# A change to a kernel

A Trainium2 kernel in raw Bass. Each change is traced through the code before it is run; then its result is given, and at the end why.

## The inputs

From the reference program:

~~~python
D_MODEL = 1024
BATCH = 1
SEQ = 256
DEPTH = 1
D_MIX = D_MODEL
D_CONV = D_MIX // 2
CONV_GROUPS = 8
D_GLA = D_MIX - D_CONV
GLA_HEADS = 4
HEAD_V = D_GLA // GLA_HEADS
HEAD_K = HEAD_V // 2
D_GLA_K = GLA_HEADS * HEAD_K
GATE_RANK = 16
GATE_NORMALIZER = 16.0
CHUNK = 64
D_FF = 2816
CONV_WIDTH = 3
EPS = 1e-6
SPLIT_SIZES = (D_CONV, D_CONV, D_CONV,
               D_GLA_K, D_GLA_K, D_GLA, D_GLA,
               GATE_RANK, GATE_RANK)
D_IN = sum(SPLIT_SIZES)
DEPTH_2 = 2
HEAD_DIM = 64
N_HEADS_TOTAL = D_MODEL // HEAD_DIM
N_HEADS_FOX = N_HEADS_TOTAL // 2
N_HEADS_SB = N_HEADS_TOTAL - N_HEADS_FOX
N_HEADS_SWA = N_HEADS_TOTAL
N_KV_SWA = max(1, N_HEADS_SWA // 8)
WINDOW = 128
Q_BLOCK = 128
ROPE_THETA = 500000.0
ROPE_DIM = HEAD_DIM // 4
D_FF_2 = ((8 * D_MODEL // 3 + 127) // 128) * 128
N_EXPERTS = 8
TOP_K = 2
D_FF_EXPERT = 7 * D_MODEL // 2
D_PLE = 256
LN_EPS = 1e-5
N_EVEN = (DEPTH_2 + 1) // 2
N_ODD = DEPTH_2 // 2
DEEPNORM_ALPHA = (2.0 * DEPTH_2) ** 0.25
def setup_inputs(seed=0):
    out = dict(first_inputs(seed))
    for name, value in second_inputs(seed + 1).items():
        if name != "x":
            out[name + "_2"] = value
    return out
def setup_inputs(seed=0):
    import zlib
    import numpy as np
    out = dict(_drawn_inputs(seed))
    spreads = {}
    factors = {'gate_bias_fwd': 3.655, 'gate_bias_bwd': 3.135, 'c_sinks_2': 7.821, 'router_b_2': 6.476}
    for name, (base, spread) in spreads.items():
        noise = np.random.default_rng([zlib.crc32(name.encode()), seed]).standard_normal(out[name].shape)
        drawn = base * np.exp(spread * noise) if base else spread * noise
        out[name] = jnp.asarray(drawn.astype(out[name].dtype))
    for name, factor in factors.items():
        out[name] = (out[name] * factor).astype(out[name].dtype)
    return out
~~~

## The kernel

This version passes the check below. Parts that the changes do not touch are left out, as marked.

~~~python
from contextlib import ExitStack
import concourse.bass as bass
from concourse import mybir
ALU = mybir.AluOpType
ACT = mybir.ActivationFunctionType
F32 = mybir.dt.float32
F32R = mybir.dt.float32r
I32 = mybir.dt.int32
U32 = mybir.dt.uint32
AX_X = mybir.AxisListType.X
P = 128
SEQ, D = 256, 1024
NT = SEQ // P
KD = D // P
NB = 512
RING = 4
# ... lines 17 to 26 left out
DH = 64
# ... lines 28 to 36 left out
N_EXP, D_EXP, D_PLE = 8, 3584, 256
KE = D_EXP // P
ITEMS = N_EXP + 3
ALPHA = 4.0 ** 0.25
SB_SETS = 3
# ... lines 42 to 47 stand in the diff
    def wide(m, k, n0, n):
        step = min(k, CHUNK // n) if n < NB else CHUNK // NB
        return (n0, n, [(k0, min(step, k - k0), m) for k0 in range(0, k, step)])
    def project(m, k, n):
        return [wide(m, k, n0, min(NB, n - n0)) for n0 in range(0, n, NB)]
    def gated(m):
        out = []
        for n0 in range(0, D_FF, NB):
            n = min(NB, D_FF - n0)
            out += [wide(m, KD, n0, n), wide(m, KD, D_FF + n0, n)]
        return out
    def ple(i):
        return [wide(w["ple_proj"][i], D_PLE // P, n0, NB) for n0 in range(0, D, NB)] + \
# ... lines 61 to 71 left out
MOE_PAIRS = D_EXP // NB
MOE_DOWN = [4] * 6 + [2, 2]
MOE_UP_CHUNKS = MOE_PAIRS * 4
MOE_CHUNKS = MOE_UP_CHUNKS + 2 * len(MOE_DOWN)
def build(nc, a, out, upto="end"):
# ... lines 77 to 86 left out
    live = set(N_STREAM[:stop])
# ... lines 88 to 94 left out
    N_STATIC = c
    width = {cc + i: n * nk for bl in phase.values() for _, cc, _, n, ps in bl for i, (_, nk, _) in enumerate(ps)}
    LOOPS = {"w_in": (3, 2 * NB), "ab_in": (3, 2 * NB), "w_up": (5, NB), "ffn_up": (5, NB)}
    with ExitStack() as ctx:
# ... lines 99 to 108 left out
        def sb(name, shape, dt=F32):
            t = at(name, shape, dt, free[0])
            free[0] += nbytes(shape)
            return t
        def layout(first, *specs):
            made = []
            for name, shape, dt in specs:
                made.append(at(name, shape, dt, first))
                first += nbytes(shape)
            return made
        sems = {}
        def S(name):
            if name not in sems:
                sems[name] = ctx.enter_context(nc.semaphore(name))
            return sems[name]
# ... lines 124 to 129 left out
        ident = sb("ident", [P, P])
        ones = sb("ones", [P, P])
        tri_incl = sb("tri_incl", [P, P])
        tri_excl = sb("tri_excl", [P, P])
        neg_from = sb("neg_from", [P, P])
        neg_ones = sb("neg_ones", [P, P])
        tri_fwd = sb("tri_fwd", [P, P])
        tri_bwd = sb("tri_bwd", [P, P])
        slot_row = sb("slot_row", [P, P])
        head_gain = sb("head_gain", [P, HEAD_V])
        rb_row = sb("rb_row", [P, N_EXP])
        stat = sb("stat", [P, 16])
        bn = sb("bn", [P, NT, 2, 6])
# ... lines 143 to 148 stand in the diff
        (junk,) = layout(at_xt, ("junk", [P, NT, D], F32))
        (p0, logd, tmp0, cum, e1, e2, e3, qk0, conv_w, gate_w, dec, ss8) = layout(
            at_phase, ("p0", [P, NT, D_IN], F32), ("logd", [P, NT, NB], F32), ("tmp0", [P, NT, NB], F32),
            ("cum", [P, 4, SEQ], F32), ("e1", [P, 4, SEQ], F32), ("e2", [P, 4, SEQ], F32),
            ("e3", [P, 4, SEQ], F32), ("qk0", [P, 4, SEQ], F32), ("conv_w", [P, 3, D_HALF], F32),
            ("gate_w", [2 * RANK + 1, 2 * N_GK], F32), ("dec", [P, 4, 4], F32), ("ss8", [P, 3, 8], F32))
        o_logd = at_phase + nbytes([P, NT, D_IN])
        (kout, st, lrt) = layout(
            o_logd, ("kout", [P, NT, NB], F32),
            ("st", [P, 2, 2, 2 * NT, P], F32),
            ("lrt", [2 * RANK + 1, SEQ], F32))
        (state, q_half) = layout(
            at_xt, ("state", [P, 4, 4, HEAD_V], F32), ("q_half", [P, 2, 4, SEQ], F32))
# ... lines 162 to 164 left out
        (p1, qk1, pt, stick, mask_fox, neg_head, ct, fbias, lf, cq, smx, mask_sb, keep_sb) = layout(
            at_phase, ("p1", [P, NT, AB_IN], F32), ("qk1", [P, 8, SEQ], F32), ("pt", [P, 2, SCW], F32),
# ... lines 167 to 170 left out
        (s_all,) = layout(at_xt, ("s_all", [P, N_AB, SCW], F32))
        (p2, qk2, pt2, mask_swa, kdup, rope, rtmp, smx2, sink, s_more) = layout(
            at_phase, ("p2", [P, NT, SWA_IN], F32), ("qk2", [P, 10, SEQ], F32), ("pt2", [P, 2, SCW], F32),
            ("mask_swa", [P, SCW], F32), ("kdup", [P, NT, N_KV, 2, DH], F32),
            ("rope", [P, 2, NT, ROPE_HALF], F32), ("rtmp", [P, 4, NT, 18 * ROPE_HALF], F32),
            ("smx2", [P, 2, 6, NT, 8], F32), ("sink", [P, N_SWA], F32), ("s_more", [P, N_AB, SCW], F32))
        (pn, ppt_hi, ppt_lo) = layout(
# ... lines 178 to 190 stand in the diff
        def sb_bank(g, u):
            return psum[:, (4, 6, 0)[g % SB_SETS] + u, :]
# ... lines 193 to 199 left out
        N_BEFORE_MOE = chunk0.get("moe", N_STATIC)
        R_ITEM = MOE_CHUNKS // RING
# ... lines 202 to 236 left out
        def _(sp):
            for t in range(NT):
                sp.dma_start(x[:, t, :], a["x"][0, t * P:(t + 1) * P, :]).then_inc(S(f"x_landed{t}"), 16)
            def load(k, r, src, nk, n):
                sp.wait_ge(S("lo_ready"), k + 1 + RING * r)
                sp.dma_start(w_raw[:, k % RING, 0:nk * n].rearrange("p (k n) -> p k n", n=n), src)\
                  .then_inc(S(f"w_landed{k % RING}"), 16)
            def loads(name, r0=0):
                def body(blocks, r):
                    for _, cc, n0, n, ps in blocks:
                        for i, (k0, nk, m) in enumerate(ps):
                            load(cc + i, r + r0, m[k0 * P:(k0 + nk) * P, sl(ncol(name, n0, r), n)]
                                 .rearrange("(k p) n -> p k n", p=P), nk, n)
                split_loop(sp, name, body)
# ... lines 251 to 264 stand in the diff
                            load(k, r, moe_down[bass.ds(e, 1), k0 * P:(k0 + nk) * P, n0:n0 + NB]
# ... lines 266 to 278 stand in the diff
            for q in range(2):
                sp.wait_ge(S("ple_added"), 3 + q)
                sp.dma_start(out[0, :, q * NB:(q + 1) * NB].rearrange("(t p) n -> p t n", p=P), x[:, :, q * NB:(q + 1) * NB])\
                  .then_inc(S("out_landed"), 16)
            sp.wait_ge(S("out_landed"), 32)
        def kv_place(g, c_):
            order = [[(0, 0), (1, 0), (0, 2), (1, 2), (2, 2), (3, 2)], [(0, 1), (1, 1), (2, 3), (3, 3), (2, 1), (3, 1)]]
            i = order[c_ % 2].index((g, c_))
            return scr[:, 2 * (c_ % 2) + i // 4, (i % 4) * P:(i % 4 + 1) * P]
# ... lines 288 to 291 left out
        def _(pool):
            def one(ins):
                pool.drain()
            def gain_row(i):
# ... lines 296 to 298 left out
                pool.dma_start(gain[:, i % 2, :], a[g][l:l + 1, :].broadcast_to([P, D]))\
                    .then_inc(S(f"gain_landed{i % 2}"), 16)
            def keep(t, pattern, first, per_row, fill=0.0, op=ALU.is_ge):
                one(pool.affine_select(out=t, in_=t, pattern=pattern, compare_op=op, fill=fill, base=first,
# ... lines 303 to 308 stand in the diff
                               base=0, channel_multiplier=1).then_inc(S("ident_ready"), 1)
            pool.dma_start(conv_w[:], a["conv_a"].broadcast_to([P, 3, D_HALF])).then_inc(S("conv_w_landed"), 16)
            pool.dma_start(head_gain[:], a["gla_head_norm"].broadcast_to([P, HEAD_V])).then_inc(S("head_gain_landed"), 16)
            pool.dma_start(rb_row[:], a["router_b_2"].broadcast_to([P, N_EXP])).then_inc(S("rb_landed"), 16)
# ... lines 313 to 316 left out
            pool.iota(slot_row[:], pattern=[[1, P]], base=0, channel_multiplier=0,
                      allow_small_or_imprecise_dtypes=True)
            one(None)
            for src, r, cc in (("gate_up_fwd", 0, 0), ("gate_up_bwd", RANK, N_GK)):
                pool.dma_start(gate_w[r:r + RANK, cc:cc + N_GK], a[src][0]).then_inc(S("gate_w_landed"), 16)
            for src, cc in (("gate_bias_fwd", 0), ("gate_bias_bwd", N_GK)):
                pool.dma_start(gate_w[2 * RANK:2 * RANK + 1, cc:cc + N_GK], a[src]).then_inc(S("gate_w_landed"), 16)
# ... lines 324 to 339 left out
            for dst, src in ((gv[1:P, :, :], gc[0:P - 1, :, :]), (gv[0:1, 1:2, :], gc[P - 1:P, 0:1, :]),
                             (ya[0:P - 1, :, :], gc[1:P, :, :]), (ya[P - 1:P, 0:1, :], gc[0:1, 1:2, :])):
                pool.dma_start(dst, src).then_inc(S("shift_landed"), 16)
# ... lines 343 to 349 left out
            pool.tensor_tensor(ya, ya, p0[:, :, C_GB:C_GB + D_HALF], ALU.mult).then_inc(S("ya_ready"), 1)
            if "w_up" in live:
                pool.wait_ge(S("t_source"), 2 * NT)
                pool.dma_start(cw_rows[:], a["conv_ffn"][0].rearrange("j (k p) -> k j p", p=P)).then_inc(S("cw_landed"), 16)
                pool.dma_start(rw[:], a["router_w_2"][0].rearrange("(k p) e -> p k e", p=P)).then_inc(S("rw_landed"), 16)
# ... lines 355 to 358 left out
            if "ab_in" in live:
# ... lines 360 to 362 left out
                pool.dma_start(fbias[:], a["ab_b_f_2"].broadcast_to([P, N_AB])).then_inc(S("fbias_landed"), 16)
# ... lines 364 to 377 left out
            if "qkv" in live:
# ... lines 379 to 384 left out
                pool.dma_start(sink[:], a["c_sinks_2"].broadcast_to([P, N_SWA])).then_inc(S("sink_landed"), 16)
                one(pool.memset(mask_swa[:], 0.0))
                keep(mask_swa[:, 0:P], [[-1, P]], 0, 1, NEG)
                keep(mask_swa[:, P:SCW], [[-1, SEQ]], P, 1, NEG)
                keep(mask_swa[:, P:SCW], [[1, SEQ]], -1, -1, NEG)
                pool.drain().then_inc(S("swa_mask_ready"), 1)
# ... lines 391 to 396 stand in the diff
            for s in range(2):
                act.sem_inc(S(f"acc_free{s}"), 1)
            def copy(o, i, func=ACT.Copy, **kw):
                return act.activation(o, i, func, **kw)
# ... lines 401 to 411 left out
            def operand(m):
                for j in range(4):
                    act.wait_ge(S("t_ready"), 4 * m + j + 1)
                    copy(xt_hi[:, 4 * (j % 2):4 * (j % 2) + 4, (j // 2) * P:(j // 2 + 1) * P],
                         scr[:, j, :].rearrange("p (k n) -> p k n", n=P)).then_inc(S("xt_hi_ready"), 1)
# ... lines 417 to 452 left out
            copy(lrt[0:2 * RANK, :], scr[0:2 * RANK, 0, 0:SEQ])\
                .then_inc(S("lrt_ready"), 1)
            act.wait_ge(S("gate_pre"), 1)
            log_sigmoid_tail(tmp0[:], scr[:, 2:4, :]).then_inc(S("gate_ln"), 1)
            evacuate("w_in", p0)
            act.wait_ge(S("qk_t"), 1)
            copy(qk0[:, 0:2, :], scr[:, 1, :].rearrange("p (f n) -> p f n", n=SEQ), scale=HEAD_K ** -0.5)
# ... lines 460 to 465 stand in the diff
            act.wait_ge(S("q_in"), 1)
            act.wait_ge(S("q_half_zero"), 1)
            for par in range(2):
                v = lambda t: t.rearrange("p g (c q n) -> p (g c) q n", q=2, n=GLA_CHUNK)[:, :, par, :]
                i = copy(v(q_half[:, par]), v(e1[:]))
            i.then_inc(S("q_half_ready"), 1)
            for t in range(NT):
                act.wait_ge(S("kout_t"), t + 1)
                copy(kout[:, t, :], scr[:, 3 * t, :]).then_inc(S("kout_ready"), 1)
# ... lines 475 to 478 left out
            copy(e2[:], psum[:, 0:4, 0:SEQ], ACT.Square).then_inc(S("o_sq"), 1)
# ... lines 480 to 484 left out
            def up_conv(blocks, r):
                (bg, cg, n0, n, _), (bv, cv, _, _, _) = blocks
                j, nc_ = n0 // NB, n // P
                end = cv + (cv - cg)
# ... lines 489 to 504 left out
                wait_used(act, end)
# ... lines 506 to 526 left out
            if "ab_in" in live:
# ... lines 528 to 531 left out
                for g in range(2):
                    for tile in range(4):
                        act.wait_ge(S("ab_t"), 4 * g + tile + 1)
                        copy(qk1[:, 2 * tile:2 * tile + 2, :], scr[:, tile, :].rearrange("p (f n) -> p f n", n=SEQ),
                             scale=DH ** -0.5 if tile < 2 else 1.0).then_inc(S("qk1_ready"), 1)
# ... lines 537 to 540 left out
                def sb_weights(g):
                    act.wait_ge(S("sb_masked"), g + 1)
                    a_ = stick[:, g % SB_SETS]
                    copy(a_, a_, ACT.Exp).then_inc(S("sb_a"), 1)
# ... lines 545 to 567 left out
            def round_p(i):
                act.wait_ge(S("p_t"), i + 1)
                copy(ppt_hi[:], scr[:, 3, :].rearrange("p (k n) -> p k n", n=SEQ)).then_inc(S("ppt_hi_ready"), 1)
# ... lines 571 to 594 left out
            if "qkv" in live:
                operand(7)
                evacuate("qkv", p2)
                for j in range(3):
                    act.wait_ge(S("swa_t"), j + 1)
                    nb = 4 if j < 2 else 2
                    if j < 2:
                        copy(qk2[:, 4 * j:4 * j + 4, :], scr[:, 2 * (j % 2):2 * (j % 2) + 2, :]
                             .rearrange("p b (f n) -> p (b f) n", n=SEQ), scale=DH ** -0.5)\
                            .then_inc(S("qk2_ready"), 1)
                    else:
                        copy(qk2[:, 8:10, :], scr[:, 0, :].rearrange("p (f n) -> p f n", n=SEQ))\
# ... lines 607 to 611 left out
                pace("c_out")
                root(6)
# ... lines 614 to 626 stand in the diff
                    wait_used(act, c0 + 4 * j + 2, r)
                    if j:
                        act.wait_ge(S("mh_ready"), MOE_PAIRS * i + j)
                    copy(mg[:], psum[:, 2 * (j % 2), :], ACT.Silu).then_inc(S("mg_ready"), 1)
                    rounds(4 * j + 4, 4 * j + 6, r)
                    if j:
                        act.wait_ge(S("mh_t"), MOE_PAIRS * i + j)
                        copy(mh_hi[:, 4 * j - 4:4 * j, :], psum[:, 6 + (j - 1) % 2, :].rearrange("p (k n) -> p k n", n=P))\
                            .then_inc(S("mh_hi_ready"), 1)
                    rounds(4 * j + 6, 4 * j + 8, r)
                j = MOE_PAIRS
                act.wait_ge(S("mh_t"), MOE_PAIRS * i + j)
# ... lines 639 to 666 stand in the diff
                me.chunk += RING
                ple(1, 10, n_items * R_ITEM)
        @block.vector
        def _(dve):
            me = Place()
            dve.sem_inc(S("lo_ready"), RING)
            TT, STT, TS = dve.tensor_tensor, dve.scalar_tensor_tensor, dve.tensor_scalar
            def split_chunk(k, r, n):
                dve.wait_ge(S("hi_ready"), k + 1 + RING * r)
                TT(w_lo[:, k % RING, 0:n], w_raw[:, k % RING, 0:n], w_hi[:, k % RING, 0:n].bitcast(F32), ALU.subtract)\
# ... lines 677 to 698 left out
            def rms_before(n, i):
# ... lines 700 to 705 left out
                dve.sem_inc(S("gain_used"), 1)
            def rms_after(n, i, name, done):
# ... lines 708 to 720 left out
                dve.sem_inc(S("gain_used"), 1)
# ... lines 722 to 728 left out
            def follow_add(name):
                for bb, cc, n0, n, ps in phase[name]:
# ... lines 731 to 733 left out
                    dve.sem_inc(S(f"acc_free{bb % 2}"), 1)
            def layer_norm(n, i, src=x):
# ... lines 736 to 747 left out
                dve.sem_inc(S("gain_used"), 2)
# ... lines 749 to 758 left out
            STT(logd[:], scr[:, 2:4, :], 0.0, tmp0[:], ALU.min, ALU.subtract).then_inc(S("logd_ready"), 1)
# ... lines 760 to 791 left out
            for step in range(3):
                for g in range(4):
                    src, dst = (step, step + 1) if g < 2 else (3 - step, 2 - step)
# ... lines 795 to 800 left out
            dve.sem_inc(S("state_ready"), 1)
            dve.sem_inc(S("e2_free"), 1)
# ... lines 803 to 810 left out
            TS(ss8[:, 0, :], ss8[:, 2, :], 1.0 / HEAD_V, RMS_EPS, ALU.mult, ALU.add).then_inc(S("o_ms"), 1)
# ... lines 812 to 830 left out
            def up_conv(blocks, r):
                (bg, cg, n0, n, _), (bv, cv, _, _, _) = blocks
                j, nc_ = n0 // NB, n // P
                def outer_taps(h, u, bb):
# ... lines 835 to 841 left out
                    dve.sem_inc(S(f"acc_free{bb % 2}"), 1)
                round_to(cv + 2)
                outer_taps(0, ug, bg)
                dve.sem_inc(S("gate_conv"), 1)
# ... lines 846 to 851 left out
            def split_h(q, j, nc_):
                dve.wait_ge(S("ht_hi_ready"), q + 1)
                o = (slice(None), slice(4 * j, 4 * j + nc_))
                TT(ht_lo[o], uv[:, 0:nc_, :], ht_hi[o].bitcast(F32), ALU.subtract).then_inc(S("ht_ready"), 1)
# ... lines 856 to 902 left out
            if "ab_in" in live:
# ... lines 904 to 944 left out
                dve.sem_inc(S("t_source"), NT)
# ... lines 946 to 949 left out
            def up_gated(blocks, r):
# ... lines 951 to 956 left out
                TT(uv[:, 0:nc_, :], ug[:, 0:nc_, :], acc_tall(bv % 2, nc_), ALU.mult).then_inc(S(f"acc_free{bv % 2}"), 1)
                dve.drain().then_inc(S("h_ready"), 1)
                split_h(KP + j, j, nc_)
            def split_p(i):
                dve.wait_ge(S("ppt_hi_ready"), i + 1)
                TT(ppt_lo[:], scr[:, 3, :].rearrange("p (k n) -> p k n", n=SEQ), ppt_hi[:].bitcast(F32), ALU.subtract)\
                    .then_inc(S("ppt_ready"), 1)
# ... lines 964 to 982 left out
            if "ple0" in live:
                ple(0, 6)
                dve.sem_inc(S("ple_x"), 1)
            if "qkv" in live:
                dve.sem_inc(S("t_source"), NT)
# ... lines 988 to 1012 left out
                dve.sem_inc(S("t_source"), NT)
            if "c_out" in live:
                operand(8)
                follow_add("c_out")
                layer_norm(6, 8)
# ... lines 1018 to 1034 stand in the diff
                    splits(4 * j + 4, 4 * j + 6, r)
                    if j:
                        lo_h(i, j - 1)
                    dve.wait_ge(S("mg_ready"), MOE_PAIRS * i + j + 1)
                    wait_used(dve, c0 + 4 * j + 4, r)
                    if j >= 2:
# ... lines 1041 to 1088 stand in the diff
                splits(0, 2, 0)
                TT(logits, scr[:, 0, 0:NT * N_EXP].rearrange("p (t e) -> p t e", e=N_EXP),
                   rb_row[:].unsqueeze(1).broadcast_to([P, NT, N_EXP]), ALU.add)
                dve.drain()
                for t in range(NT):
                    dve.max(top8[:, t, :], logits[:, t, :])
                dve.drain()
                TT(gap.unsqueeze(2), top8[:, :, 1:2], top8[:, :, 0:1], ALU.subtract)
                for t in range(NT):
                    dve.max_index(route_u[:, t, :], top8[:, t, :], logits[:, t, :])
                dve.drain().then_inc(S("top_gap"), 1)
                dve.tensor_copy(idxf, route_u[:])
                dve.drain()
                for k, hot in ((0, hot1), (1, hot2)):
                    TT(hot, eid8.unsqueeze(1).broadcast_to([P, NT, N_EXP]), idxf[:, :, k:k + 1].broadcast_to([P, NT, N_EXP]),
                       ALU.is_equal)
# ... lines 1105 to 1155 stand in the diff
                        item(i)
# ... lines 1157 to 1162 stand in the diff
            if "ple1" in live:
                r = n_items * R_ITEM
                me.chunk += RING
                ple(1, 10, r)
        @block.tensor
        def _(pe):
            pe.sem_inc(S("w_used"), RING)
# ... lines 1170 to 1212 left out
            def turn(o, i):
                return pe.transpose(o, i, ident[:])
# ... lines 1215 to 1438 left out
            if "qkv" in live:
# ... lines 1440 to 1442 left out
                for j in range(3):
                    if j == 2:
                        pe.wait_ge(S("qk2_ready"), 1)
                    for f in range(4 if j < 2 else 2):
                        for t in range(NT):
                            src = p2[:, t, (4 * j + f) * P:(4 * j + f + 1) * P] if j < 2 else \
                                kdup[:, t, f, :, :].rearrange("p u n -> p (u n)")
                            o = (f % 2) * SEQ + t * P
                            i = turn(scr[:, (2 * j if j < 2 else 0) + f // 2, o:o + P], src)
                    i.then_inc(S("swa_t"), 1)
                pe.wait_ge(S("qk2_ready"), 3)
                lane = lambda h: slice(DH * (h % 2), DH * (h % 2 + 1))
                for g in range(2):
                    scores(1 + g, lambda h: qk2[lane(h), 4 * g + h // 2, :], lambda h: qk2[lane(h), 8 + g, :])
                for g in range(2):
                    attend(1 + g, (s_all, s_more)[g], lambda h, t: p2[:, t, SWA_V + g * DH:SWA_V + (g + 1) * DH], pt2)
# ... lines 1459 to 1477 stand in the diff
                def chunk(k, o, hi, lo, k0, nk, first, last):
                    pe.wait_ge(S("lo_ready"), RING + c0 + k + 1 + RING * r)
                    slot = (c0 + k) % RING
                    for kk in range(nk):
                        wh, wl = (w[:, slot, kk * NB:(kk + 1) * NB] for w in (w_hi, w_lo))
                        q = k0 + kk
                        mm(o, hi[:, q, :], wh, start=(q == first), stop=False)
                        mm(o, hi[:, q, :], wl, start=False, stop=False)
# ... lines 1486 to 1493 stand in the diff
                    for k in range(4):
                        m = turn(psum[:, 6 + j % 2, k * P:(k + 1) * P], mh[:, j % 2, k * P:(k + 1) * P])
                    m.then_inc(S("mh_t"), 1)
# ... lines 1497 to 1511 stand in the diff
                        pe.wait_ge(S("mh_split"), MOE_PAIRS * i + k0 // 4 + 1)
# ... lines 1513 to 1531 stand in the diff
                for t in range(NT):
                    for k in range(KD):
                        for q, part in enumerate((xt_hi, xt_lo)):
                            m = mm(scr[:, 0, t * N_EXP:(t + 1) * N_EXP], part[:, k, t * P:(t + 1) * P].bitcast(F32), rw[:, k, :],
                                   start=(k == 0 and q == 0), stop=(k == KD - 1 and q == 1))
                m.then_inc(S("logits"), 1)
                turn_p(1)
                pe.wait_ge(S("chosen"), 1)
                sm = lambda t: route[:, 80 + 8 * t:88 + 8 * t]
                mm(scr[:, 1, 0:8], tri_excl[:], sm(0), start=True, stop=True)
                mm(scr[:, 1, 8:16], ones[:], sm(0), start=True, stop=False)
# ... lines 1543 to 1553 stand in the diff
                    with pe.If(i < n_items):
# ... lines 1555 to 1561 stand in the diff
        "p_2", "ln_mix_g_2", "ln_mix_b_2", "ln_ffn_g_2", "ln_ffn_b_2", "ab_w_in_2", "ab_b_f_2", "ab_w_out_2",
        "c_w_qkv_2", "c_sinks_2", "c_w_out_2", "ffn_w_gate_up_2", "ffn_w_down_2", "router_w_2", "router_b_2",
        "moe_w_gate_up_2", "moe_w_down_2", "ple_w_gate_2", "ple_w_proj_2"]
UPTO = "end"
# ... lines 1566 to 1583 left out
~~~

## The check

Each version is built for the chip and then run in the instruction-level simulator with its race detector on. The run must end, and the outputs must be finite and agree with the reference within bounds. A version can fail by a data race, a semaphore race, a deadlock, NaN or inf, wrong values, a read of memory that it has not written, or a refusal by the build. The simulator fills memory that was never written with NaN and refuses most reads of bytes that still belong to an earlier tile. The race detector takes semaphore waits and drains, with what follows from them, as order. Queue order serves between TensorE's matmuls and transposes, except in the row-tile case below; on another engine it does not order a compute instruction's write after an earlier compute instruction's read, whatever the distance. It also counts as data races, when nothing orders them, two engines on one PSUM bank and 32-partition quadrant, reads included; two matmuls from different row tiles of one tiling mode into one bank and quadrant; and two Pool instructions in which different Q7 cores both read or both write the same 16 partitions, the cores being counted from each operand's start partition. A wait on an engine's compute instruction covers its earlier compute instructions. Most reads of SBUF or PSUM bytes last written under another tensor's name are refused, padding included.

## Change 1, to the kernel above

~~~diff
--- before.py
+++ after.py
@@ -42,6 +42,7 @@
 SCW = 3 * P
 NEG = -1.0e30
 DECAY = 1.0 / 16.0
+N_ZEROED = ITEMS + 1 + ITEMS - N_EXP
 N_STREAM = ["w_lr", "w_in", "w_out", "w_up", "w_down", "ab_in", "ab_out", "ffn_up", "ffn_down", "ple0", "qkv", "c_out",
             "moe", "ple1"]
 def weight_plan(w):
@@ -143,6 +144,7 @@
         route = sb("route", [P, 256])
         route_u = sb("route_u", [P, NT, 8], U32)
         route_i = sb("route_i", [P, 4], I32)
+        slot_id = sb("slot_id", [P, 2 * NT], I32)
         at_xt = free[0]
         at_phase = at_xt + 2 * nbytes([P, KD, SEQ])
         xt_hi, xt_lo = layout(at_xt, ("xt_hi", [P, KD, SEQ], F32R), ("xt_lo", [P, KD, SEQ], F32R))
@@ -178,13 +180,13 @@
             TOP - 3 * nbytes([P, NT, D_PLE]), ("pn", [P, NT, D_PLE], F32), ("ppt_hi", [P, 2, SEQ], F32R),
             ("ppt_lo", [P, 2, SEQ], F32R))
         (sig, p_out) = layout(at_phase, ("sig", [P, 2, NT, NB], F32), ("p_out", [P, NT, D], F32))
-        (xn_hi, xn_lo, xg_hi, xg_lo, mh_hi, mh_lo, mg, mh, rw) = layout(
-            at_phase, ("xn_hi", [P, NT, D], F32R), ("xn_lo", [P, NT, D], F32R), ("xg_hi", [P, KD, P], F32R),
+        (y_row, xg_hi, xg_lo, mh_hi, mh_lo, mg, mh, rw) = layout(
+            at_phase, ("y_row", [P, NT, 2, D], F32), ("xg_hi", [P, KD, P], F32R),
             ("xg_lo", [P, KD, P], F32R), ("mh_hi", [P, KE, P], F32R), ("mh_lo", [P, KE, P], F32R),
             ("mg", [P, NB], F32), ("mh", [P, 2, NB], F32), ("rw", [P, KD, N_EXP], F32))
-        (ys_hi, ys_lo, sel, selt, gslot) = layout(
-            at_xt, ("ys_hi", [P, D], F32R), ("ys_lo", [P, D], F32R), ("sel", [P, NT, P], F32R),
-            ("selt", [P, SEQ], F32R), ("gslot", [P, 1], F32))
+        (x_row, ys) = layout(at_xt, ("x_row", [P, D], F32), ("ys", [P, D], F32))
+        x_slots = nc.dram_tensor("x_slots", (ITEMS + 1, P, D), F32, kind="Internal").ap()
+        y_slots = nc.dram_tensor("y_slots", (ITEMS, P, D), F32, kind="Internal").ap()
         psum = ctx.enter_context(nc.psum_tensor("psum", [P, 8, NB], F32))
         acc = [[psum[:, 2 * s + t, :] for t in range(NT)] for s in range(2)]
         scr = psum[:, 4:8, :]
@@ -251,14 +253,20 @@
             for name in N_STREAM[:min(stop, N_STREAM.index("moe"))]:
                 loads(name)
             if "moe" in live:
-                def expert(e, r):
-                    k = N_BEFORE_MOE
+                def slot_rows(i):
+                    sp.wait_ge(S("x_scattered"), 16 * 2 * NT)
+                    sp.wait_ge(S("x_turned"), i)
+                    sp.dma_start(x_row[:], x_slots[bass.ds(i, 1)].rearrange("o p n -> (o p) n")).then_inc(S("x_row_landed"), 16)
+                def expert(e, i):
+                    k, r = N_BEFORE_MOE, i * R_ITEM
                     for j in range(MOE_PAIRS):
                         for n0 in (j * NB, D_EXP + j * NB):
                             for k0 in (0, 4):
                                 load(k, r, moe_up[bass.ds(e, 1), k0 * P:(k0 + 4) * P, n0:n0 + NB]
                                      .rearrange("e (k p) n -> p (e k) n", p=P), 4, NB)
                                 k += 1
+                        if j == MOE_PAIRS - 2:
+                            slot_rows(i + 1)
                     for n0 in (0, NB):
                         k0 = 0
                         for nk in MOE_DOWN:
@@ -266,13 +274,13 @@
                                  .rearrange("e (k p) n -> p (e k) n", p=P), nk, NB)
                             k, k0 = k + 1, k0 + nk
                 with sp.Fori(0, N_EXP) as i:
-                    expert(i, i * R_ITEM)
+                    expert(i, i)
                 sp.wait_ge(S("routed"), 1)
                 n_items = sp.value_load(route_i[0:1, 3:4], min_val=N_EXP, max_val=ITEMS)
                 for j in range(ITEMS - N_EXP):
                     with sp.If(n_items > N_EXP + j):
                         e = sp.value_load(route_i[0:1, j:j + 1], min_val=0, max_val=N_EXP - 1)
-                        expert(e, (N_EXP + j) * R_ITEM)
+                        expert(e, N_EXP + j)
                     sp.end_ifs()
                 if "ple1" in live:
                     loads("ple1", n_items * R_ITEM)
@@ -303,6 +311,10 @@
                                        channel_multiplier=per_row))
             gain_row(0)
             gain_row(1)
+            if "moe" in live:
+                one(pool.memset(e2[:], 0.0))
+                for rows in [x_slots[i] for i in range(ITEMS + 1)] + [y_slots[i] for i in range(N_EXP, ITEMS)]:
+                    pool.dma_start(rows, e2[:].rearrange("p f n -> p (f n)")).then_inc(S("slots_zeroed"), 16)
             pool.memset(ident[:], 0.0)
             one(None)
             pool.affine_select(out=ident[:], in_=ident[:], pattern=[[-1, P]], compare_op=ALU.not_equal, fill=1.0,
@@ -391,6 +403,21 @@
             if "moe" in live:
                 for i in (10, 11):
                     gain_row(i)
+                row_of = lambda t, k: bass.IndirectOffsetOnAxis(ap=slot_id[:, NT * k + t:NT * k + t + 1], axis=0)
+                rows = lambda m: m.rearrange("i p n -> (i p) n")
+                pool.wait_ge(S("slots_zeroed"), 16 * N_ZEROED)
+                pool.wait_ge(S("slot_ids"), 1)
+                for t in range(NT):
+                    for k in range(2):
+                        pool.indirect_dma_start(out=rows(x_slots), out_offset=row_of(t, k), in_=x[:, t, :], in_offset=None)\
+                            .then_inc(S("x_scattered"), 16)
+                pool.wait_ge(S("x_scattered"), 16 * 2 * NT)
+                pool.dma_start(x_row[:], x_slots[0]).then_inc(S("x_row0_landed"), 16)
+                pool.wait_ge(S("y_stored"), 1)
+                for t in range(NT):
+                    for k in range(2):
+                        pool.indirect_dma_start(out=y_row[:, t, k, :], out_offset=None, in_=rows(y_slots), in_offset=row_of(t, k))\
+                            .then_inc(S(f"y_landed{t}"), 16)
         @block.scalar
         def _(act):
             me = Place()
@@ -460,6 +487,7 @@
             copy(qk0[:, 2:4, :], scr[:, 2, :].rearrange("p (f n) -> p f n", n=SEQ)).then_inc(S("qk0_ready"), 1)
             act.wait_ge(S("cum_ready"), 1)
             copy(e1[:], cum[:], ACT.Exp).then_inc(S("gla_exp"), 1)
+            act.wait_ge(S("slots_zeroed"), 16 * N_ZEROED)
             copy(e2[:], cum[:], ACT.Exp, scale=-1.0).then_inc(S("gla_exp"), 1)
             act.wait_ge(S("cum_rest"), 1)
             copy(e3[:], e3[:], ACT.Exp).then_inc(S("gla_exp"), 1)
@@ -614,13 +642,9 @@
             def rounds(k0, k1, r):
                 for k in range(k0, k1):
                     round_chunk(N_BEFORE_MOE + k, r, item_width(k))
-            def take_item(n, k, r):
-                act.wait_ge(S("gathered"), 3 * n + 1)
-                copy(xg_hi[:], scr[:, 2:4, :].rearrange("p b (k n) -> p (b k) n", n=P)).then_inc(S("xg_hi_ready"), 1)
-                rounds(k, k + 2, r)
-                act.wait_ge(S("gathered"), 3 * n + 3)
-                copy(selt[:], scr[:, 2, 0:SEQ])
-                copy(gslot[:], scr[:, 2, SEQ:SEQ + 1]).then_inc(S("selt_ready"), 1)
+            def take_item(n):
+                act.wait_ge(S("x_turned"), n + 1)
+                copy(xg_hi[:], psum[:, 2:4, :].rearrange("p b (k n) -> p (b k) n", n=P)).then_inc(S("xg_hi_ready"), 1)
             def item(i):
                 c0, r = N_BEFORE_MOE, i * R_ITEM
                 for j in range(MOE_PAIRS):
@@ -639,28 +663,36 @@
                 copy(mh_hi[:, 4 * j - 4:4 * j, :], psum[:, 6 + (j - 1) % 2, :].rearrange("p (k n) -> p k n", n=P))\
                     .then_inc(S("mh_hi_ready"), 1)
                 k = 4 * j + 4
+                rounds(k, k + 2, r)
+                take_item(i + 1)
+                k += 2
                 for n in range(2):
                     end = MOE_UP_CHUNKS + len(MOE_DOWN) * (n + 1)
                     rounds(k, end + 2, r)
                     k = end + 2
                     wait_used(act, c0 + end, r)
-                    copy(ys_hi[:, n * NB:(n + 1) * NB], psum[:, 4 + n, :], scale=gslot[:, 0:1])\
-                        .then_inc(S("ys_hi_ready"), 1)
-                take_item(i + 1, k, r)
+                    copy(ys[:, n * NB:(n + 1) * NB], psum[:, 4 + n, :]).then_inc(S("ys_ready"), 1)
+                act.wait_ge(S("ys_ready"), 2 * i + 4)
+                act.dma_start(y_slots[bass.ds(i, 1)].rearrange("o p n -> (o p) n"), ys[:]).then_inc(S("ys_landed"), 16)
+                rounds(k, k + 1, r)
+                act.wait_ge(S("ys_landed"), 16 * i + 16)
+                rounds(k + 1, k + 2, r)
             if "moe" in live:
                 operand(9)
-                copy(xn_hi[:], x[:]).then_inc(S("xn_hi_ready"), 1)
+                act.sem_inc(S("ys_ready"), 2)
                 round_p(1)
                 rounds(0, 2, 0)
                 act.wait_ge(S("top_gap"), 1)
-                copy(route[:, 142:144], route[:, 140:142], ACT.Exp).then_inc(S("top_exp"), 1)
+                copy(route[:, 146:148], route[:, 144:146], ACT.Exp).then_inc(S("top_exp"), 1)
                 act.wait_ge(S("counted"), 1)
                 n_items = act.value_load(route_i[0:1, 3:4], min_val=N_EXP, max_val=ITEMS)
-                take_item(0, 2, 0)
+                rounds(2, 4, 0)
+                take_item(0)
                 with act.Fori(0, ITEMS) as i:
                     with act.If(i < n_items):
                         item(i)
                     act.end_ifs()
+                act.sem_inc(S("y_stored"), 1)
                 me.cap = N_STATIC
                 root(7)
             if "ple1" in live:
@@ -1018,17 +1050,10 @@
             def splits(k0, k1, r):
                 for k in range(k0, k1):
                     split_chunk(N_BEFORE_MOE + k, r, item_width(k))
-            def select(n):
-                for t in range(NT):
-                    dve.tensor_copy(cur[:, t:t + 1], slotc[:, bass.ds(n + t * ITEMS, 1)])
-                    dve.tensor_copy(cur[:, 2 + t:3 + t], combc[:, bass.ds(n + t * ITEMS, 1)])
-                dve.drain()
-                for t in range(NT):
-                    TS(sel[:, t, :], slot_row[:], cur[:, t:t + 1], None, ALU.is_equal)
-                dve.drain().then_inc(S("sel_ready"), 1)
             def take_item(n):
-                dve.wait_ge(S("gathered"), 3 * n + 2)
-                dve.tensor_copy(xg_lo[:], psum[:, 2:4, :].rearrange("p b (k n) -> p (b k) n", n=P)).then_inc(S("xg_ready"), 1)
+                dve.wait_ge(S("xg_hi_ready"), n + 1)
+                TT(xg_lo[:], psum[:, 2:4, :].rearrange("p b (k n) -> p (b k) n", n=P), xg_hi[:].bitcast(F32), ALU.subtract)\
+                    .then_inc(S("xg_ready"), 1)
             def item(i):
                 c0, r = N_BEFORE_MOE, i * R_ITEM
                 for j in range(MOE_PAIRS):
@@ -1041,48 +1066,32 @@
                         dve.wait_ge(S("mh_t"), MOE_PAIRS * i + j - 1)
                     TT(mh[:, j % 2, :], mg[:], psum[:, 2 * (j % 2) + 1, :], ALU.mult).then_inc(S("mh_ready"), 1)
                     splits(4 * j + 6, 4 * j + 8, r)
-                    if j == 1:
-                        dve.wait_ge(S("gathered"), 3 * i + 3)
-                        select(i + 1)
                 lo_h(i, MOE_PAIRS - 1)
                 k = 4 * MOE_PAIRS + 4
-                for n in range(2):
-                    end = MOE_UP_CHUNKS + len(MOE_DOWN) * (n + 1)
-                    splits(k, end + 2, r)
-                    k = end + 2
-                    dve.wait_ge(S("ys_hi_ready"), 2 * i + n + 1)
-                    o = slice(n * NB, (n + 1) * NB)
-                    STT(ys_lo[:, o], psum[:, 4 + n, :], gslot[:, 0:1], ys_hi[:, o].bitcast(F32), ALU.mult, ALU.subtract)\
-                        .then_inc(S("ys_ready"), 1)
+                splits(k, k + 2, r)
                 take_item(i + 1)
-                for t in range(NT):
-                    dve.wait_ge(S("scattered"), 2 * i + t + 1)
-                    TT(y[:, t, :], y[:, t, :], psum[:, 4 * t:4 * t + 2, :].rearrange("p b n -> p (b n)"), ALU.add)\
-                        .then_inc(S("y_added"), 1)
-                splits(k, k + 2, r)
+                splits(k + 2, MOE_CHUNKS + 4, r)
                 dve.drain()
             def lo_h(i, j):
                 dve.wait_ge(S("mh_hi_ready"), MOE_PAIRS * i + j + 1)
                 TT(mh_lo[:, 4 * j:4 * j + 4, :], psum[:, 6 + j % 2, :].rearrange("p (k n) -> p k n", n=P),
                    mh_hi[:, 4 * j:4 * j + 4, :].bitcast(F32), ALU.subtract).then_inc(S("mh_split"), 1)
             tok = lambda c, w=N_EXP: route[:, c:c + NT * w].rearrange("p (t e) -> p t e", e=w)
-            logits, top8, hot1, hot2, comb, selm, rank1 = (tok(16 * k) for k in range(7))
-            slotc, combc = route[:, 112:135], route[:, 148:171]
-            gap, gap_e, g1, g2 = (route[:, c:c + 2] for c in (140, 142, 144, 146))
-            row8 = lambda k: route[:, 170 + 8 * k:178 + 8 * k]
-            cnt, over, over_before, pick, tmp8, eid8, one8 = (row8(k) for k in range(7))
-            eidf = route[:, 226:230]
-            cur = route[:, 230:234]
-            idxf = route[:, 234:250].rearrange("p (t e) -> p t e", e=8)
+            logits, top8, hot1, hot2, slot_of, selm, past = (tok(16 * k) for k in range(7))
+            on1, on2, idxf = tok(112), tok(128), tok(234)
+            gap, gap_e, g1, g2 = (route[:, c:c + 2] for c in (144, 146, 148, 150))
+            row8 = lambda k: route[:, 152 + 8 * k:160 + 8 * k]
+            cnt, over, over_upto, pick, tmp8, eid8, one8, first8, past8 = (row8(k) for k in range(9))
+            eidf = route[:, 224:228]
+            slotf = route[:, 228:232].rearrange("p (k t) -> p k t", t=NT)
             if "moe" in live:
                 operand(9)
-                dve.wait_ge(S("xn_hi_ready"), 1)
-                TT(xn_lo[:], x[:], xn_hi[:].bitcast(F32), ALU.subtract)
                 TS(y[:], x[:], ALPHA, None, ALU.mult)
-                dve.memset(slotc[:, NT * ITEMS:], 0.0)
-                dve.sem_inc(S("y_added"), 2)
                 dve.memset(one8, 1.0)
                 dve.tensor_copy(eid8, slot_row[:, 0:N_EXP])
+                dve.drain()
+                TS(first8, eid8, float(P), None, ALU.mult)
+                TS(past8, eid8, -float(P), float((N_EXP - 2) * P), ALU.mult, ALU.add)
                 dve.wait_ge(S("logits"), 1)
                 dve.wait_ge(S("rb_landed"), 16)
                 split_p(1)
@@ -1105,51 +1114,51 @@
                 dve.drain()
                 TT(selm, hot1, hot2, ALU.add)
                 dve.drain().then_inc(S("chosen"), 1)
+                dve.wait_ge(S("ranks"), 1)
+                ranks = scr[:, 1, 0:NT * N_EXP].rearrange("p (t e) -> p t e", e=N_EXP)
+                of_tiles = lambda v: v.unsqueeze(1).broadcast_to([P, NT, N_EXP])
+                TS(over, scr[:, 1, 16:24], float(P), None, ALU.is_gt)
+                TS(past, ranks, float(P), None, ALU.is_ge)
+                TT(slot_of, ranks, of_tiles(first8), ALU.add)
+                dve.drain()
+                dve.tensor_tensor_scan(over_upto, one8, over, 0.0, ALU.mult, ALU.add)
+                dve.reduce_sum(eidf[:, 3:4], over, AX_X)
+                dve.drain()
+                STT(past8, over_upto, float(P), past8, ALU.mult, ALU.add)
+                TS(route_i[:, 3:4], eidf[:, 3:4], float(N_EXP), None, ALU.add).then_inc(S("counted"), 1)
+                dve.drain()
+                TT(past, past, of_tiles(past8), ALU.mult)
+                dve.drain()
+                TT(slot_of, slot_of, past, ALU.add)
+                dve.drain()
+                for k, (on, hot) in enumerate(((on1, hot1), (on2, hot2))):
+                    TT(on, slot_of, hot, ALU.mult)
+                dve.drain()
+                for k, on in enumerate((on1, on2)):
+                    dve.reduce_sum(slotf[:, k, :], on, AX_X)
+                dve.drain()
+                dve.tensor_copy(slot_id[:], route[:, 228:232])
+                dve.drain().then_inc(S("slot_ids"), 1)
+                splits(2, 4, 0)
                 dve.wait_ge(S("top_exp"), 1)
-                dve.wait_ge(S("ranks"), 1)
-                sc, cc_ = (v.rearrange("p (t i) -> p t i", i=ITEMS) for v in (slotc[:, 0:NT * ITEMS], combc[:, 0:NT * ITEMS]))
-                TS(rank1, scr[:, 1, 0:NT * N_EXP].rearrange("p (t e) -> p t e", e=N_EXP), 1.0, None, ALU.add)
-                dve.tensor_copy(cnt, scr[:, 1, 16:24])
                 TS(g2, gap_e, 1.0, None, ALU.add)
-                dve.drain()
-                TT(rank1, rank1, selm, ALU.mult)
-                TS(over, cnt, float(P), None, ALU.is_gt)
+                TT(tmp8, over_upto, over, ALU.subtract)
+                dve.drain()
                 dve.reciprocal(g1, g2)
                 dve.drain()
-                TS(sc[:, :, 0:N_EXP], rank1, -1.0, None, ALU.add)
                 TT(g2, g1, gap_e, ALU.mult)
-                dve.tensor_tensor_scan(over_before, one8, over, 0.0, ALU.mult, ALU.add)
-                dve.reduce_sum(eidf[:, 3:4], over, AX_X)
-                dve.drain()
-                for hot, g in ((hot1, g1), (hot2, g2)):
-                    TT(hot, hot, g.unsqueeze(2).broadcast_to([P, NT, N_EXP]), ALU.mult)
-                dve.drain()
-                TT(comb, hot1, hot2, ALU.add)
-                TT(cc_[:, :, 0:N_EXP], hot1, hot2, ALU.add)
-                dve.drain()
-                select(0)
-                TS(route_i[:, 3:4], eidf[:, 3:4], float(N_EXP), None, ALU.add).then_inc(S("counted"), 1)
-                TT(over_before, over_before, over, ALU.subtract)
-                take_item(0)
-                splits(2, 4, 0)
-                dve.drain()
                 for k in range(ITEMS - N_EXP):
-                    TS(pick, over_before, float(k), None, ALU.is_equal)
+                    TS(pick, tmp8, float(k), None, ALU.is_equal)
                     dve.drain()
                     TT(pick, pick, over, ALU.mult)
                     dve.drain()
-                    TT(tmp8, pick, eid8, ALU.mult)
+                    TT(pick, pick, eid8, ALU.mult)
                     dve.drain()
-                    dve.reduce_sum(eidf[:, k:k + 1], tmp8, AX_X)
-                    for src, dst in ((rank1, sc), (comb, cc_)):
-                        TT(hot1, src, pick.unsqueeze(1).broadcast_to([P, NT, N_EXP]), ALU.mult)
-                        dve.drain()
-                        dve.reduce_sum(dst[:, :, N_EXP + k], hot1, AX_X)
-                        dve.drain()
-                    TS(sc[:, :, N_EXP + k], sc[:, :, N_EXP + k], -1.0 - P, None, ALU.add)
+                    dve.reduce_sum(eidf[:, k:k + 1], pick, AX_X)
                     dve.drain()
                 dve.tensor_copy(route_i[:, 0:3], eidf[:, 0:3])
                 dve.drain().then_inc(S("routed"), 1)
+                take_item(0)
                 n_items = dve.value_load(route_i[0:1, 3:4], min_val=N_EXP, max_val=ITEMS)
                 with dve.Fori(0, ITEMS) as i:
                     with dve.If(i < n_items):
@@ -1157,6 +1166,10 @@
                     dve.end_ifs()
                 me.cap = N_STATIC
                 for t in range(NT):
+                    dve.wait_ge(S(f"y_landed{t}"), 32)
+                    for k, g in enumerate((g1, g2)):
+                        STT(y[:, t, :], y_row[:, t, k, :], g[:, t:t + 1], y[:, t, :], ALU.mult, ALU.add)
+                        dve.drain()
                     for h in range(2):
                         dve.bn_stats(bn[:, t, h, :], y[:, t, h * NB:(h + 1) * NB])
                 layer_norm(7, 10, y)
@@ -1459,19 +1472,10 @@
             if "c_out" in live:
                 operand(8, y)
                 project("c_out", xh, xl)
-            def gather(part, b0):
+            def turn_x(n):
                 for k in range(KD):
-                    for t in range(NT):
-                        m = mm(psum[:, b0 + k // 4, (k % 4) * P:(k % 4 + 1) * P], part[:, t, k * P:(k + 1) * P],
-                               sel[:, t, :], start=(t == 0), stop=(t == NT - 1))
-                m.then_inc(S("gathered"), 1)
-            def turn_sel(n):
-                pe.wait_ge(S("xg_hi_ready"), n + 1)
-                for t in range(NT):
-                    turn(psum[:, 6, t * P:(t + 1) * P], sel[:, t, :].bitcast(F32))
-                for t in range(NT):
-                    m = mm(psum[:, 6, SEQ:SEQ + 1], sel[:, t, :].bitcast(F32), cur_pe[:, t:t + 1], start=(t == 0), stop=(t == NT - 1))
-                m.then_inc(S("gathered"), 1)
+                    m = turn(psum[:, 2 + k // 4, (k % 4) * P:(k % 4 + 1) * P], x_row[:, k * P:(k + 1) * P])
+                m.then_inc(S("x_turned"), 1)
             def item(i):
                 c0, r = N_BEFORE_MOE, i * R_ITEM
                 pe.wait_ge(S("xg_ready"), i + 1)
@@ -1486,8 +1490,6 @@
                         m = mm(o, lo[:, q, :], wh, start=False, stop=(q == last))
                     m.then_inc(S("w_used"), 1)
                 def turn_h(j):
-                    if j == 0:
-                        pe.wait_ge(S("selt_ready"), i + 1)
                     pe.wait_ge(S("mh_ready"), MOE_PAIRS * i + j + 1)
                     if j >= 2:
                         pe.wait_ge(S("mh_split"), MOE_PAIRS * i + j - 1)
@@ -1497,15 +1499,13 @@
                 for j in range(MOE_PAIRS):
                     if j >= 2:
                         pe.wait_ge(S("mh_ready"), MOE_PAIRS * i + j - 1)
-                    elif j == 0:
-                        pe.wait_ge(S("y_added"), 2 * i + 1)
                     for h in range(2):
                         for u in range(2):
                             chunk(4 * j + 2 * h + u, psum[:, 2 * (j % 2) + h, :], xg_hi, xg_lo, 4 * u, 4, 0, KD - 1)
                         if h == 0 and j:
                             turn_h(j - 1)
                 k = MOE_UP_CHUNKS
-                pe.wait_ge(S("y_added"), 2 * i + 2)
+                pe.wait_ge(S("ys_ready"), 2 * i + 2)
                 for n in range(2):
                     k0 = 0
                     for nk in MOE_DOWN:
@@ -1513,19 +1513,9 @@
                         chunk(k, psum[:, 4 + n, :], mh_hi, mh_lo, k0, nk, 0, KE - 1)
                         if k == MOE_UP_CHUNKS:
                             turn_h(MOE_PAIRS - 1)
+                            pe.wait_ge(S("x_row_landed"), 16 * i + 16)
+                            turn_x(i + 1)
                         k, k0 = k + 1, k0 + nk
-                pe.wait_ge(S("sel_ready"), i + 2)
-                gather(xn_hi, 6)
-                gather(xn_lo, 2)
-                pe.wait_ge(S("ys_ready"), 2 * i + 2)
-                for t in range(NT):
-                    for n in range(2):
-                        for q, part in enumerate((ys_hi, ys_lo)):
-                            m = mm(psum[:, 4 * t + n, :], selt[:, t * P:(t + 1) * P], part[:, n * NB:(n + 1) * NB],
-                                   start=(q == 0), stop=(q == 1))
-                    m.then_inc(S("scattered"), 1)
-                turn_sel(i + 1)
-            cur_pe = route[:, 232:234]
             if "moe" in live:
                 operand(9, x)
                 pe.wait_ge(S("rw_landed"), 16)
@@ -1543,11 +1533,9 @@
                 mm(scr[:, 1, 8:16], tri_excl[:], sm(1), start=False, stop=True)
                 mm(scr[:, 1, 16:24], ones[:], sm(0), start=True, stop=False)
                 mm(scr[:, 1, 16:24], ones[:], sm(1), start=False, stop=True).then_inc(S("ranks"), 1)
-                pe.wait_ge(S("sel_ready"), 1)
                 pe.wait_ge(S("ppt_ready"), 2)
-                gather(xn_hi, 6)
-                gather(xn_lo, 2)
-                turn_sel(0)
+                pe.wait_ge(S("x_row0_landed"), 16)
+                turn_x(0)
                 pe.wait_ge(S("counted"), 1)
                 n_items = pe.value_load(route_i[0:1, 3:4], min_val=N_EXP, max_val=ITEMS)
                 with pe.Fori(0, ITEMS) as i:
@@ -1555,7 +1543,7 @@
                         item(i)
                     pe.end_ifs()
             if "ple1" in live:
-                pe.wait_ge(S("y_added"), 2 * n_items + 2)
+                pe.wait_ge(S("xg_ready"), n_items + 1)
                 ple(1, 10, n_items * R_ITEM)
 _INS = ["x", "norm_mix_pre", "norm_mix_post", "norm_ffn_pre", "norm_ffn_post", "w_in", "conv_a", "gate_up_fwd",
         "gate_bias_fwd", "gate_up_bwd", "gate_bias_bwd", "gla_head_norm", "w_out", "w_up", "conv_ffn", "w_down",
~~~

### Trace

1. Hunks in order.
- `N_ZEROED` = 11+1+3 = 15.
- New `slot_id` [P,4] I32, 16 bytes.
- `y_row` (16 KiB) takes the place of `xn_hi`/`xn_lo`. `x_row` and `ys` (4 KiB each) sit at `at_xt`. DRAM `x_slots` has 12 items, `y_slots` 11.
- SP: `slot_rows(i + 1)` in `expert`.
- Pool: zeroing from `e2`, scatter, first row load, final gather.
- ACT: wait before `e2`, new `take_item`, `ys` store, new rounding order.
- DVE: new `take_item`, new routing columns, slot arithmetic, final combine.
- PE: `turn_x` replaces gather/scatter. Waits `y_added`, `selt_ready` and `sel_ready` go; `ys_ready` and `xg_ready` serve.

2. Zeroing. Pool memsets `e2`, `one` drains, and the loop issues 12 + 3 = 15 DMAs, for 240 in `slots_zeroed`. `e2` holds 4*256 = 1024 floats per partition, which is D. Does anything overwrite `e2` early? From `o_logd`, `kout` covers 4096 bytes, `st` 8192, and `lrt` 1024 at the start of `e1`; none reaches `e2`. ACT's first shown write, `copy(e2[:], cum[:], ...)`, is preceded by the wait for 240. Some aliases are in left-out lines, so no more can be said. Waiting for the full total avoids the shared-semaphore trap of partial counts.

3. Route columns. Seven 16-wide fields end at 112. `on1` is 112-127, `on2` 128-143, gap/gap_e/g1/g2 144-151, nine rows 152-223, `eidf` 224-227, `slotf` 228-231, `idxf` 234-249. No overlap. ACT's Exp reads 144:146 and writes 146:148, which match. PE's `sm(t)` at 80+8t is still `selm`.

4. Slot arithmetic. For rank < 128, slot = 128e + rank. For rank 128 in the first overflowing expert, `past8` = -128e + 768 + 128, so slot = 128+896 = 1024, item 8 row 0. The third overflow at rank 255 gives 255+768+384 = 1407, the last row of item 10. At most three experts can exceed 128 out of 512 choices. The scan is inclusive, so `tmp8 = over_upto - over` is the exclusive count the pick loop needs. Do repeated indices occur in one scatter? Each DMA has one k and 128 different tokens; ranks differ within an expert, so all indices are unique.

5. Same-engine order on DVE. The Trainium skill's VectorE page says a same-engine read after write is not safe by queue order. `first8` and `past8` follow a drain after `eid8`; `over`, `past` and `slot_of` are drained before use. So are `over_upto`, `past8`, `past`, `slot_of`, `on1/on2`, `slotf`, and `slot_id` before `slot_ids`. `g2` is rewritten after the drain that follows `reciprocal`. The next trip's `TS` rewrites `pick` only after a drain behind `reduce_sum`. This closes.

6. Scatter and first load. Pool waits for 240 and `slot_ids`, scatters `x` four times, waits for 64, then loads `x_row`. `x_row` overlays the first 4 KiB of `xt_hi`, read by PE for the logits. DVE waited `ranks`, a later PE increment, before `slot_ids`, so those reads are over. `x` is first rewritten in the last `layer_norm`, behind DVE's wait for `y_landed`, issued after Pool's `x_scattered` wait.

7. x_row ring. SP `slot_rows(1)` in item 0 waits `x_turned` >= 1, met by `turn_x(0)`, then brings `x_row_landed` to 16. PE in item 0 waits 16 before `turn_x(1)`. Item 5: SP waits `x_turned` 6, PE waits 96. Item 10: `slot_rows(11)` reads the twelfth block, zeroed, and PE waits 176. Only one such load is ever in flight. SP's wait for 64 also orders its DRAM reads after zeroing and scatter.

8. Deadlock in the item? SP stops at chunk 24 for `x_turned` i+1, raised in the previous item or before item 0. In item 0 it also needs the scatter, which depends on `slot_ids`; DVE signals that before `splits(2, 4, 0)` and with only chunks 0-1 needed. ACT waits `counted`, raised before DVE waits on chunks 2-3. At the tail PE runs chunk 28, `turn_h(6)`, `turn_x(i+1)`, chunk 29. ACT copies `mh_hi` first, then rounds 32-33, which need chunks 28-29 used, then takes the rows. PE needs chunks 29-31, already split. No cycle.

9. Chunk counts. Per item 44 chunks, lead 4. ACT: 4-31 in the loop, 32-33, 34-37, 38-45, 46, 47. DVE: 4-31, 32-33, then `splits(k + 2, MOE_CHUNKS + 4, r)` = 34-47. Both reach 48. ACT's `wait_used` at 44 comes after rounding to 46, so PE can finish chunk 43.

10. PSUM banks 2-3. Is `turn_x(i+1)` on them while pair j=5 is read? `turn_h(6)` waited `mh_ready` 7i+7, later than DVE's j=5 read, which itself waited `mg_ready` from ACT. ACT then copies `xg_hi`, and DVE reads the same banks only after `xg_hi_ready`. PE refills them in the next item after `xg_ready` i+2. The skill's PSUM page counts read against read as a collision too; these reads are ordered.

11. Other banks after the removed waits. Banks 0-1 at the next item: `mh_ready` for j=6 was waited. Bank 6: the `mh_split` wait with k0=24 demands 7i+7, so `lo_h` is over. Banks 4-5: PE waits `ys_ready` 2i+2; item 0 is met by `act.sem_inc(..., 2)`, item 1 needs 4, both copies of item 0. For item 0, DVE's reads of logits and ranks precede `xg_ready` 1. The turns inside the bank-4 group go to banks 6 and 2-3, so they clear none of its bits.

12. xg, mh, mg reuse. `xg_hi` is rewritten after `x_turned` i+2, a PE increment behind all up chunks. `mh` and `mg` of the next item follow `mh_t` 7i+7, waited directly by ACT and through `mh_hi_ready` by DVE.

13. `ys`. ACT waits its own copies (`ys_ready` 2i+4, item 0: 4), stores, and waits `ys_landed` 16i+16 before the item ends, so neither the rewrite nor `y_stored` runs early. `ys` overlays the second half of `xt_hi`, dead after logits. Items 0-7 always store all 128 rows; items 8-10 were zeroed, and ACT had already waited that zeroing.

14. Final gather. Pool waits `y_stored` and loads `y_row[:, t, k]` with `slot_id[:, NT*k+t]`, matching `slotf[:, k, t]`. DVE waits 32, the full two DMAs. k=0 takes g1, k=1 takes g2. Both in-place sums are drained before `bn_stats`.

15. Does PE's early start of `ple1` endanger `y_row`, which `sig` and `p_out` overlay? PE waits `xg_ready` n_items+1 and may fill accumulators, but ACT passes `root(7)` first, and DVE writes follow its drained reads. The body of `root` is left out; its place before `ple` is what the printed lines give. The projection's banks 0-3 were freed by that same `xg_ready`. Banks 4-5 are for the operand turns, which need the normalised `x`.

16. Legality. All PSUM reads are by ACT or DVE, one PSUM tensor per instruction; indirect DMA is on Pool; ACT's store is a plain HWDGE copy. Growth is 32 bytes.

17. Weighing. No fault stands. The riskiest access is `turn_x(i + 1)` into banks 2-3 in the middle of the down projection, closed by `pe.wait_ge(S("mh_ready"), MOE_PAIRS * i + j + 1)` in `turn_h` and by `xg_ready` at the next item. Some doubt stays with unseen aliases of `e2`. The forecast is a pass.

Verdict before the run: it passes the check (chance of passing: 82 in 100).

### Result

The version passed the check.

## Why change 1 passed

A near version failed with a data race:

~~~text
RaceCondition: Single-core race (core 0)
WRITE(lrt_89) without proper synchronization with prior op READ(e1_79) that updates None to 16, but this WRITE only waited on None >= 0. The prior op is SDMA packets on SWDGE queue 0 (qPoolDynamic) engines 0,1,2,3,4,5,6,7,8,9,10,11,12,13,14,15 (#2 on engine 0).
Prior Instruction I-1673 :  PL DMACopy out=[dt.float32@x_slots_set:[[1024, 128], [1, 1024]]] in=[dt.float32@e1_79_set:[[1024, 128], [1, 1024]]] queue=qPoolDynamic mode=Copy oob_is_err=True cce_op=AluOpType.bypass single_packet=False ant_dge_precooked=False  update:S[slots_zeroed]+=16
[cut]
~~~

From that version to this one (the hunks that bear on the fault; 2 others are left out):

~~~diff
--- before.py
+++ after.py
@@ -43,4 +43,5 @@
 NEG = -1.0e30
 DECAY = 1.0 / 16.0
+N_ZEROED = ITEMS + 1 + ITEMS - N_EXP
 N_STREAM = ["w_lr", "w_in", "w_out", "w_up", "w_down", "ab_in", "ab_out", "ffn_up", "ffn_down", "ple0", "qkv", "c_out",
             "moe", "ple1"]
@@ -312,7 +313,7 @@
             gain_row(1)
             if "moe" in live:
-                one(pool.memset(e1[:], 0.0))
-                for i in range(ITEMS + 1):
-                    pool.dma_start(x_slots[i], e1[:].rearrange("p f n -> p (f n)")).then_inc(S("slots_zeroed"), 16)
+                one(pool.memset(e2[:], 0.0))
+                for rows in [x_slots[i] for i in range(ITEMS + 1)] + [y_slots[i] for i in range(N_EXP, ITEMS)]:
+                    pool.dma_start(rows, e2[:].rearrange("p f n -> p (f n)")).then_inc(S("slots_zeroed"), 16)
             pool.memset(ident[:], 0.0)
             one(None)
@@ -405,5 +406,5 @@
                 row_of = lambda t, k: bass.IndirectOffsetOnAxis(ap=slot_id[:, NT * k + t:NT * k + t + 1], axis=0)
                 rows = lambda m: m.rearrange("i p n -> (i p) n")
-                pool.wait_ge(S("slots_zeroed"), 16 * (ITEMS + 1))
+                pool.wait_ge(S("slots_zeroed"), 16 * N_ZEROED)
                 pool.wait_ge(S("slot_ids"), 1)
                 for t in range(NT):
@@ -486,6 +487,6 @@
             copy(qk0[:, 2:4, :], scr[:, 2, :].rearrange("p (f n) -> p f n", n=SEQ)).then_inc(S("qk0_ready"), 1)
             act.wait_ge(S("cum_ready"), 1)
-            act.wait_ge(S("slots_zeroed"), 16 * (ITEMS + 1))
             copy(e1[:], cum[:], ACT.Exp).then_inc(S("gla_exp"), 1)
+            act.wait_ge(S("slots_zeroed"), 16 * N_ZEROED)
             copy(e2[:], cum[:], ACT.Exp, scale=-1.0).then_inc(S("gla_exp"), 1)
             act.wait_ge(S("cum_rest"), 1)
~~~

The weak place is the zero source of the 15 slot DMAs. Their reads stay open until `slots_zeroed` reaches 240, so no instruction may write those bytes earlier under any name.

By the layout sizes, `kout` (4096 bytes) plus `st` (8192) puts `lrt` at 12288 past `o_logd`, where `e1` starts; its 1024 bytes end inside `e1`, so `e2` has no alias among these three. After Pool's own memset, the first printed write of `e2` is the Exp copy, and `act.wait_ge(S("slots_zeroed"), 16 * N_ZEROED)` stands directly before it.

The near version read `e1` instead. Its wait stood before `copy(e1[:], cum[:], ACT.Exp)`, but `lrt` is filled earlier. The message names exactly this: a write of `lrt_89` against I-1673's DMA read of `e1_79`, with no wait on its count. Which `lrt` writer it was is cut off.

The rule comes from the check's text and the message: a compute instruction's write needs a wait or an explicit drain, or what follows from them, that covers the earlier DMA read. The DMA skill page agrees that only the full count of the completion semaphore shows the transfer finished. The overlap comes from the code.

The trace in hindsight. The forecast was right. Step 2 decided it: it placed `lrt` at the start of `e1`, found that none of the three tensors reaches `e2`, and matched 15 DMAs to the wait for 240. The near run confirms that the neighbouring buffer was the dangerous one. Step 2 left possible aliases of `e2` in left-out lines; the pass settles that for the simulator. Step 15 rests on the left-out body of `root` and on an inferred use of banks 4-5; the pass settles it for the check only. Chip behaviour was not run.

To carry over. When a scratch buffer becomes the source of background DMAs, add up the byte offsets of every overlaid tensor and find each engine's earliest write under any name; a wait for the full DMA count, or a drain that covers the DMAs, or what follows from them, must precede each of those, not just the first write under the buffer's own name.
